# A change to a kernel

A Trainium2 kernel in Tile. Each change is traced through the code before it is run; then its result is given, and at the end why.

## The inputs

From the reference program:

~~~python
D_MODEL = 1024
BATCH = 1
SEQ = 256
DEPTH = 1
N_META = 16
CONV_CH = 512
CONV_KERNEL = 31
RWKV_WIDTH = 512
RWKV_HEAD = 64
RWKV_HEADS = RWKV_WIDTH // RWKV_HEAD
RANK_W = 64
RANK_A = 64
RANK_G = 128
N_BRANCH = 2
SHIFT_TOTAL = 3 * RWKV_WIDTH + RANK_W + RANK_A + RANK_G
IN_SPLITS = [CONV_CH, 2 * CONV_CH, 2 * CONV_CH + SHIFT_TOTAL]
IN_TOTAL = 2 * CONV_CH + SHIFT_TOTAL + N_BRANCH * D_MODEL
RWKV_SPLITS = [RWKV_WIDTH, 2 * RWKV_WIDTH, 3 * RWKV_WIDTH, 3 * RWKV_WIDTH + RANK_W, 3 * RWKV_WIDTH + RANK_W + RANK_A]
PEER_HEADS = 8
PEER_NKEYS = 128
PEER_EXPERTS = PEER_NKEYS * PEER_NKEYS
PEER_DHALF = 128
PEER_TOPK = 16
TOK_BLOCK = 256
RMS_EPS = 1e-6
LN_EPS = 1e-5
GN_EPS = 64e-5
DEPTH_2 = 2
N_MEM = 256
GLA_HEADS = 6
GLA_DK = 64
GLA_DV = 128
GLA_K = GLA_HEADS * GLA_DK
GLA_V = GLA_HEADS * GLA_DV
GLA_GATE_RANK = 16
GLA_TAU = 16.0
GLA_CHUNK = 64
SB_HEADS = 12
SB_DIM = 64
SB_W = SB_HEADS * SB_DIM
SB_BLOCK = 128
MEM_HEADS = 4
MEM_DIM = 64
PEER_KEYS = 128
def setup_inputs(seed=0):
    out = dict(first_inputs(seed))
    for name, value in second_inputs(seed + 1).items():
        if name != "x":
            out[name + "_2"] = value
    return out
def setup_inputs(seed=0):
    import zlib
    import numpy as np
    out = dict(_drawn_inputs(seed))
    spreads = {}
    factors = {'g_mix': 2.885,
     'conv_b': 2.915,
     'conv_ln_g': 3.823,
     'conv_ln_b': 3.883,
     'w_up': 6.371,
     'k_k': 3.321,
     'k_a': 2.985,
     'gn_g': 4.021,
     'gn_b': 4.138,
     'g_final': 4.083,
     'mem_2': 3.422,
     'a_b_gate_2': 4.829,
     'a_head_g_2': 4.441,
     'a_w_mem_kv_2': 3.774,
     'b_w_mem_kv_2': 4.361}
    for name, (base, spread) in spreads.items():
        noise = np.random.default_rng([zlib.crc32(name.encode()), seed]).standard_normal(out[name].shape)
        drawn = base * np.exp(spread * noise) if base else spread * noise
        out[name] = __import__('jax').numpy.asarray(drawn.astype(out[name].dtype))
    for name, factor in factors.items():
        out[name] = (out[name] * factor).astype(out[name].dtype)
    return out
~~~

## The kernel

This version passes the check below. Parts that the changes do not touch are left out, as marked.

~~~python
from contextlib import ExitStack, nullcontext
import concourse.bass as bass
import concourse.tile as tile
from concourse import mybir
F32 = mybir.dt.float32
F32R = mybir.dt.float32r
U32 = mybir.dt.uint32
I32 = mybir.dt.int32
AF = mybir.ActivationFunctionType
OP = mybir.AluOpType
AX = mybir.AxisListType
PSUM = bass.MemoryType.PSUM
TAIL = 3
# ... lines 14 to 29 left out
class Net:
    def __init__(self, ctx, nc, tc):
        self.nc, self.tc = nc, tc
        self.cst = ctx.enter_context(tc.tile_pool(name="cst", bufs=1))
        self.sp = ctx.enter_context(tc.tile_pool(name="sp", bufs=PARTS))
        self.xp = ctx.enter_context(tc.tile_pool(name="xp", bufs=1))
        self.ps = ctx.enter_context(tc.tile_pool(name="ps", bufs=2, space=PSUM))
        iota_i = self.sp.tile([128, 128], I32, tag="raw", name="iota_i", bufs=RAW)
        nc.gpsimd.iota(iota_i, pattern=[[1, 128]], base=0, channel_multiplier=0)
        self.iota = self.cst.tile([128, 128], F32, name="iota")
        nc.vector.tensor_copy(self.iota, iota_i)
        col_i = self.sp.tile([128, 1], I32, tag="raw", name="col_i", bufs=RAW)
        nc.gpsimd.iota(col_i, pattern=[[0, 1]], base=0, channel_multiplier=1)
        self.col = self.cst.tile([128, 1], F32, name="col")
        nc.vector.tensor_copy(self.col, col_i)
        self.ident = self.cst.tile([128, 128], F32, name="ident")
# ... lines 46 to 55 left out
    def stream(self, ap, n=1024):
        nc = self.nc
        raw = self.sp.tile([128, n], F32, tag="raw", name="raw", bufs=RAW)
        nc.sync.dma_start(raw, ap)
        hi = self.sp.tile([128, n], F32R, tag="hi", name="hi")
        lo = self.sp.tile([128, n], F32R, tag="lo", name="lo")
# ... lines 62 to 70 left out
        nc.vector.tensor_tensor(lo, src, hi.bitcast(F32), op=OP.subtract)
# ... lines 72 to 81 left out
    def proj_T(self, wblk, xh, xl, n):
        hi, lo = self.stream(wblk)
        pa = self.ps.tile([128, 512], F32, tag="a", name="pz", bufs=4)
        if self.mark is not None:
            self.mm8(pa[:, :n], hi, lo, xh, xl)
            return pa[:, :n]
        for c in range(8):
            s = slice(c * 128, c * 128 + 128)
            self.mm3(pa[:, :n], hi[:, s], lo[:, s], xh[:, c], xl[:, c], c == 0, c == 7)
        return pa[:, :n]
    def proj_T4(self, wblk, xh, xl):
        hi, lo = self.stream(wblk)
        pa = self.ps.tile([128, 2, 256], F32, tag="a", name="pz4", bufs=4)
        for j in range(2):
            for c in range(4):
                s = slice((j * 4 + c) * 128, (j * 4 + c) * 128 + 128)
                self.mm3(pa[:, j], hi[:, s], lo[:, s], xh[:, c], xl[:, c], c == 0, c == 3)
        return pa
    def proj_nat(self, wrows, xh, xl, order=None):
        order = order or range(wrows.shape[0])
        po = [self.ps.tile([128, 512], F32, tag="y", name="po", bufs=4) for i in range(4)]
        self.acc_nat(po, order, lambda c: (xh[:, c], xl[:, c], *self.stream(wrows[c])))
        return po
    def acc_nat(self, po, order, get):
# ... lines 106 to 108 left out
        def step(k, q, xh, xl, hi, lo):
# ... lines 110 to 112 left out
            mm(po[q], xh[:, ts], hi[:, h], start=f, stop=False)
            mm(po[q], xh[:, ts], lo[:, h], start=False, stop=False)
            mm(po[q], xl[:, ts], hi[:, h], start=False, stop=l)
# ... lines 116 to 120 left out
        for q in range(4):
            for i, o in enumerate(ops):
                step(nk - TAIL + i, q, *o)
    def rms_diag(self, pool, src, n):
        nc = self.nc
        st = pool.tile([128, 4], F32, tag="rs", name="rs", bufs=2)
        for i, x in enumerate(src):
            junk = pool.tile([128, x.shape[1]], F32, tag="junk", name="junk")
            nc.scalar.activation(junk[:n], x, AF.Square, accum_out=st[:n, i:i + 1])
        if len(src) == 2:
            nc.vector.tensor_tensor(st[:n, 0:1], st[:n, 0:1], st[:n, 1:2], op=OP.add)
        nc.scalar.activation(st[:n, 2:3], st[:n, 0:1], AF.Sqrt, scale=1.0 / 1024, bias=self.eps[RMS_EPS][:n])
        nc.vector.reciprocal(st[:n, 3:4], st[:n, 2:3])
        dg = pool.tile([128, 128], F32, tag="rdiag", name="rdiag", bufs=2)
        self.ready = nc.vector.tensor_scalar(dg[:n, :n], self.ident[:n, :n], st[:n, 3:4], None, op0=OP.mult)
        return st[:n, 3:4], dg[:n, :n]
    def to_xT(self, nat, xh, xl, col, diag=None, gvec=None, pool=None, n=128, halves=(0, 1), tag="a", defer=None):
        nc = self.nc
        for half in halves:
            pt = self.ps.tile([128, 4, 128], F32, tag=tag, name="ptr", bufs=4)
            for c in range(4):
                cc = half * 4 + c
                x = nat[:, cc * 128:cc * 128 + 128]
                if diag is None:
                    nc.tensor.transpose(pt[:, c, :n], x, self.ident[:n, :n])
                else:
                    nc.tensor.matmul(pt[:, c, :n], x, diag, start=True, stop=True)
            h = slice(half * 4, half * 4 + 4)
            src = pt[:, :, :n]
            if gvec is not None:
                xf = pool.tile([128, 4, 128], F32, tag="xf", name="xf", bufs=6)
                self.mark = nc.vector.tensor_tensor(xf[:, :, :n], src, gvec[:, h, None].to_broadcast([128, 4, n]),
                                                    op=OP.mult)
                src = xf[:, :, :n]
            hi, lo = xh[:, h, col:col + n], xl[:, h, col:col + n]
            if defer is None:
                self.split(hi, lo, src)
            else:
                nc.scalar.copy(hi, src)
                defer.append(lambda lo=lo, hi=hi, src=src: nc.vector.tensor_tensor(lo, src, hi.bitcast(F32),
# ... lines 161 to 207 stand in the diff
        V, S, PE = nc.vector, nc.scalar, nc.tensor
        NE = 0.60653065971263342
        with ExitStack() as ctx:
            mp = ctx.enter_context(tc.tile_pool(name="mp", bufs=1))
            vec = mp.tile([128, NV1], F32, name="vec")
            def vc(name, i=None):
                s = VO1[name]
                return vec[:, s] if i is None else vec[:, s.start + i:s.start + i + 1]
            xh = self.xp.tile([128, 8, 272], F32R, tag="xh", name="xh1")
            xl = self.xp.tile([128, 8, 272], F32R, tag="xl", name="xl1")
            with tc.tile_pool(name="st", bufs=1) as st:
                xs_ = []
                for tt in (1, 2, 0):
                    n = 16 if tt == 0 else 128
                    xi = st.tile([128, 1024], F32, tag="xi", name="xi", bufs=3)
                    nc.sync.dma_start(xi[:n], a["meta"] if tt == 0 else a["x"][tt * 128 - 128:tt * 128])
# ... lines 224 to 227 left out
                for tt, n, xi in xs_:
                    with tc.issue_after(self.ready.ins):
                        r, dg = self.rms_diag(st, [xi[:n]], n)
                        self.to_xT(xi[:n], xh, xl, 0 if tt == 0 else tt * 128 - 112, dg, vc("g_mix"), st, n=n,
# ... lines 232 to 235 left out
            cd = ctx.enter_context(tc.tile_pool(name="cd", bufs=1))
            f1x = ExitStack()
            f1 = f1x.enter_context(tc.tile_pool(name="f1", bufs=1))
            omu = f1.tile([128, 14], F32, name="omu")
            V.tensor_scalar(omu, vc("mu"), -1.0, 1.0, op0=OP.mult, op1=OP.add)
            zf = f1.tile([128, 14, 272], F32, name="zf")
            for n, i in enumerate((4, 5, 6, 7, 12, 13, 0, 1, 2, 3, 8, 9, 10, 11)):
                if n == PARTS:
                    self.mark = None
                pz = self.proj_T(a["w_in"][8 + i], xh, xl, 272)
                z = f1.tile([128, 273], F32, tag="z", name="z", bufs=3)
                nc.gpsimd.memset(z[:, 0:1], 0.0)
                S.copy(z[:, 1:], pz)
                S.activation(zf[:, i], pz, AF.Copy, scale=omu[:, i:i + 1])
                V.scalar_tensor_tensor(zf[:, i], z[:, 0:272], vc("mu", i), zf[:, i], op0=OP.mult, op1=OP.add)
            r_, k_, v_ = zf[:, 0:4], zf[:, 4:8], zf[:, 8:12]
# ... lines 252 to 254 left out
            V.tensor_scalar(h64s, m["h64"], 1.0 / 64, None, op0=OP.mult)
            on = mp.tile([128, 128], F32, name="on")
            nc.gpsimd.memset(on, 1.0 / 512)
            cu = cd.tile([128, 4, 302], F32, name="cu")
            nc.gpsimd.memset(cu[:, :, 0:30], 0.0)
            acc = mp.tile([128, 4, 256], F32, name="acc")
            def gate_proj(i):
                t = mp.tile([128, 256], F32, tag="gt", name="gt", bufs=2)
                S.copy(t, self.proj_T(a["w_in"][22 + i], xh[:, :, 16:], xl[:, :, 16:], 256))
# ... lines 264 to 267 left out
            def filler():
                for i in range(4):
                    pz = self.proj_T(a["w_in"][4 + i], xh, xl, 272)
                    S.activation(cu[:, i, 30:], pz, AF.Sigmoid)
                    yield
                    pz = self.proj_T(a["w_in"][i], xh, xl, 272)
                    V.tensor_tensor(cu[:, i, 30:], cu[:, i, 30:], pz, op=OP.mult)
                    yield
                for i in range(4):
                    for j in range(31):
                        V.scalar_tensor_tensor(acc[:, i], cu[:, i, 16 + j:272 + j], cw(j, i),
                                               acc[:, i] if j else vc("conv_b", i).to_broadcast([128, 256]),
                                               op0=OP.mult, op1=OP.add)
                        if j % 8 == 7:
                            yield
                    for q in (2 * i, 2 * i + 1):
                        gate_proj(q)
                        yield
                yield from conv_norm()
                for i in range(8, 16):
                    gate_proj(i)
                    yield
            def conv_norm():
                sq = cu.rearrange("p a t -> p (a t)")[:, :1024].rearrange("p (a t) -> p a t", a=4)
                pm = self.ps.tile([128, 512], F32, tag="y", name="pcm", bufs=4)
                for i in range(4):
                    PE.matmul(pm[:, :256], on, acc[:, i], start=i == 0, stop=i == 3)
                V.tensor_tensor(acc, acc, pm[:, None, :256].to_broadcast([128, 4, 256]), op=OP.subtract)
                S.activation(sq, acc, AF.Square)
                yield
                pm = self.ps.tile([128, 512], F32, tag="y", name="pcv", bufs=4)
                for i in range(4):
                    PE.matmul(pm[:, :256], on, sq[:, i], start=i == 0, stop=i == 3)
                rs = mp.tile([128, 256], F32, name="rsc")
                S.activation(rs, pm[:, :256], AF.Sqrt, bias=self.eps[LN_EPS])
                V.reciprocal(rs, rs)
                yield
                V.tensor_tensor(acc, acc, rs[:, None, :].to_broadcast([128, 4, 256]), op=OP.mult)
                for i in range(4):
                    S.activation(acc[:, i], acc[:, i], AF.Silu, scale=vc("conv_ln_g", i), bias=vc("conv_ln_b", i))
                yield
# ... lines 309 to 316 left out
            kk = f1.tile([128, 4, 272], F32, name="kk")
            sq = f1.tile([128, 4, 272], F32, tag="t1", name="sq", bufs=2)
            V.tensor_tensor(kk, k_, vc("k_k")[:, :, None].to_broadcast([128, 4, 272]), op=OP.mult)
            fl = lambda t: t.rearrange("p a t -> p (a t)")
            S.activation(fl(sq), fl(kk), AF.Square)
# ... lines 322 to 327 left out
            pt = self.ps.tile([128, 4, 128], F32, tag="y", name="pt8", bufs=4)
            for p in range(4):
                PE.transpose(pt[:8, p], hs[:, p], self.ident)
            S.copy(hsT[:8], pt[:8])
# ... lines 332 to 338 left out
            for p in range(4):
                pn = self.ps.tile([128, 512], F32, tag="y", name="pn", bufs=4)
                PE.matmul(pn[:, :272], hsT[:8, p], n8, start=True, stop=True)
                V.tensor_tensor(kk[:, p], kk[:, p], pn[:, :272], op=OP.mult)
# ... lines 343 to 347 left out
            F = {}
            for nme in ("ld", "av", "cs"):
                F[nme] = f1.tile([128, 4, 272], F32, name=nme)
            gg = mp.tile([128, 4, 256], F32, name="gg")
            for p in range(4):
                ps_ = slice(p * 128, p * 128 + 128)
                pw = self.ps.tile([128, 512], F32, tag="y", name="pw", bufs=4)
                PE.matmul(pw[:, :272], wu[0:64, ps_], tl[0:64], start=True, stop=True)
                S.activation(F["ld"][:, p], pw[:, :272], AF.Sigmoid, bias=vc("w0", p))
                pw = self.ps.tile([128, 512], F32, tag="y", name="pw", bufs=4)
                PE.matmul(pw[:, :272], wu[64:128, ps_], zf[64:128, 12], start=True, stop=True)
                S.activation(F["av"][:, p], pw[:, :272], AF.Sigmoid, bias=vc("a0", p))
            fill(1)
            V.tensor_scalar(fl(F["ld"]), fl(F["ld"]), -NE, None, op0=OP.mult)
            d0 = f1.tile([128, 272], F32, name="d0")
            nc.gpsimd.memset(d0, 1.0)
            nc.gpsimd.memset(d0[:, 0:1], 0.0)
            nc.gpsimd.memset(d0[:, 16:272].rearrange("p (n c) -> p n c", c=64)[:, :, 0], 0.0)
            for p in range(4):
                V.tensor_tensor_scan(F["cs"][:, p], d0, F["ld"][:, p], 0.0, op0=OP.mult, op1=OP.add)
            fill(1)
            k2 = f1.tile([128, 4, 272], F32, name="k2")
            V.scalar_tensor_tensor(k2, F["av"], -1.0, vc("k_a")[:, :, None].to_broadcast([128, 4, 272]),
                                   op0=OP.add, op1=OP.mult)
            V.scalar_tensor_tensor(fl(k2), fl(k2), 1.0, fl(k_), op0=OP.add, op1=OP.mult)
            bb = F["av"]
            V.tensor_tensor(fl(bb), fl(bb), fl(kk), op=OP.mult)
# ... lines 375 to 412 stand in the diff
            for p in range(4):
                V.scalar_tensor_tensor(rk[:, p], r_[:, p, 16:], vc("r_k", p), k2[:, p, 16:], op0=OP.mult, op1=OP.mult)
            for q in range(2):
                pb = self.ps.tile([128, 2, 256], F32, tag="y", name="pbon", bufs=4)
                for p in range(2):
                    PE.matmul(pb[:, p], m["h64"], rk[:, 2 * q + p], start=True, stop=True)
                V.tensor_tensor(bonus[:, 2 * q:2 * q + 2], pb, v_[:, 2 * q:2 * q + 2, 16:], op=OP.mult)
            for p in range(4):
                pw = self.ps.tile([128, 512], F32, tag="y", name="pw", bufs=4)
                PE.matmul(pw[:, :256], gu[:, p * 128:p * 128 + 128], sg, start=True, stop=True)
                S.copy(gg[:, p], pw[:, :256])
            fill(1)
            f1x.close()
# ... lines 426 to 566 stand in the diff
                while gens:
                    for g in list(gens):
                        try:
                            next(g)
                        except StopIteration:
                            gens.remove(g)
            st_ = {}
            def later(g, k):
                for _ in range(k):
                    yield
                yield from g
            lockstep(prepare(0), prepare(1), prepare(2), prepare(3))
            lockstep(sequence(0, 4, st_), later(prepare(4),6))
            lockstep(sequence(4, 5, st_))
            chx.close()
            if stop == "O":
                nc.sync.dma_start(a["dbg"], O)
                return
            tx = ctx.enter_context(tc.tile_pool(name="tx", bufs=1))
            for q in range(2):
                s2 = slice(2 * q, 2 * q + 2)
                pm = self.ps.tile([128, 2, 256], F32, tag="y", name="pgm", bufs=4)
                for p in range(2):
                    PE.matmul(pm[:, p], h64s, O[:, 2 * q + p], start=True, stop=True)
                V.tensor_tensor(O[:, s2], O[:, s2], pm, op=OP.subtract)
            so = tx.tile([128, 4, 256], F32, tag="sq", name="so", bufs=2)
            S.activation(so, O, AF.Square)
            pm = self.ps.tile([128, 512], F32, tag="y", name="pgv", bufs=4)
            for p in range(4):
                PE.matmul(pm[:8, :256], hs[:, p], so[:, p], start=p == 0, stop=p == 3)
            g8 = tx.tile([8, 256], F32, name="g8")
            S.activation(g8, pm[:8, :256], AF.Sqrt, scale=1.0 / 64, bias=self.eps[GN_EPS][:8])
            V.reciprocal(g8, g8)
            for q in range(2):
                s2 = slice(2 * q, 2 * q + 2)
                pm = self.ps.tile([128, 2, 256], F32, tag="y", name="pgr", bufs=4)
                for p in range(2):
                    PE.matmul(pm[:, p], hsT[:8, 2 * q + p], g8, start=True, stop=True)
                V.tensor_tensor(O[:, s2], O[:, s2], pm, op=OP.mult)
            for p in range(4):
                V.tensor_scalar(O[:, p], O[:, p], vc("gn_g", p), vc("gn_b", p), op0=OP.mult, op1=OP.add)
            V.tensor_tensor(O, O, bonus, op=OP.add)
            V.tensor_tensor(O, O, gg, op=OP.mult)
            oh, ol = (tx.tile([128, 4, 256], F32R, name="oy" + x) for x in "hl")
            self.split(oh, ol, O)
# ... lines 612 to 625 stand in the diff
                t = tx.tile([128, 2, 256], F32, tag="tg", name="tg", bufs=2)
                V.tensor_tensor(t, gb[:, s2], pz, op=OP.mult)
                V.tensor_tensor(ga[:, s2], ga[:, s2], t, op=OP.add)
                self.split(mh[:, s2], ml[:, s2], ga[:, s2])
            hx = []
            grow = self.rows(tx, a["g_ffn_row"], "g")
            for tt in range(2):
                h = tx.tile([128, 1024], F32, tag="h1t", name="h1t", bufs=2)
                nc.sync.dma_start(h, a["x"][tt * 128:tt * 128 + 128])
                hx.append(h)
            po = self.proj_nat(a["w_o"], mh, ml)
            self.add_rms(tx, hx, po, grow, xh_out, xl_out)
            for tt in range(2):
                nc.gpsimd.dma_start(a["h1"][tt * 128:tt * 128 + 128], hx[tt])
    def rows(self, pool, src, tag):
        t = pool.tile([128, 1024], F32, tag=tag, name="row" + tag)
        self.nc.gpsimd.dma_start(t, src.partition_broadcast(128))
# ... lines 643 to 650 left out
    def add_rms(self, pool, s, po, grow, xh, xl, norm=False):
        V = self.nc.vector
        late = []
        for tt in range(2):
            t = s[tt]
            H = [slice(i * 512, i * 512 + 512) for i in range(2)]
            for i in range(2):
                V.tensor_tensor(t[:, H[i]], t[:, H[i]], po[2 * tt + i], op=OP.add)
            r, dg = self.rms_diag(pool, [t[:, h] for h in H], 128)
            tg = pool.tile([128, 1024], F32, tag="tgr", name="tgr", bufs=2)
            for h in H:
                self.mark = V.tensor_tensor(tg[:, h], t[:, h], grow[:, h], op=OP.mult)
            if xh is not None:
# ... lines 664 to 669 left out
    def add_ln(self, pool, s, po, a, which, xh=None, xl=None, dst=None):
        nc, V = self.nc, self.nc.vector
# ... lines 672 to 674 left out
        H = [slice(i * 512, i * 512 + 512) for i in range(2)]
        late = []
        for tt in range(2):
            t = s[tt]
            st = pool.tile([128, 2, 6], F32, tag="lnst", name="lnst", bufs=2)
            mv = pool.tile([128, 4], F32, tag="lnmv", name="lnmv", bufs=2)
            for i, c in enumerate(H):
                V.scalar_tensor_tensor(t[:, c], t[:, c], ALPHA, po[2 * tt + i], op0=OP.mult, op1=OP.add)
                V.bn_stats(st[:, i], t[:, c])
            V.bn_aggr(mv[:, 0:2], st)
            nc.scalar.activation(mv[:, 2:3], mv[:, 1:2], AF.Sqrt, bias=self.eps[LN_EPS])
            for c in H:
                V.scalar_tensor_tensor(t[:, c], t[:, c], mv[:, 0:1], grow[:, c], op0=OP.subtract, op1=OP.mult)
            V.reciprocal(mv[:, 3:4], mv[:, 2:3])
            for i, c in enumerate(H):
                self.mark = V.scalar_tensor_tensor(t[:, c], t[:, c], mv[:, 3:4], brow[:, c], op0=OP.mult, op1=OP.add)
                if xh is not None:
                    self.to_xT(t, xh, xl, tt * 128, halves=(i,), tag="ay"[tt], defer=late)
                else:
                    nc.sync.dma_start(dst[tt * 128:tt * 128 + 128, c], t[:, c])
            if xh is not None and dst is not None:
                nc.gpsimd.dma_start(dst[tt * 128:tt * 128 + 128], t)
# ... lines 697 to 699 left out
    def mem_kv(self, mp, a, wk, wv):
        nc, S = self.nc, self.nc.scalar
        mh, ml = (mp.tile([128, 8, 256], F32R, name="mem" + x) for x in "hl")
        for i in range(2):
            raw = self.sp.tile([128, 4, 256], F32, tag="raw", name="memr", bufs=RAW)
            nc.sync.dma_start(raw, a["memT"][:, 4 * i:4 * i + 4])
            self.split(mh[:, 4 * i:4 * i + 4], ml[:, 4 * i:4 * i + 4], raw)
# ... lines 707 to 711 left out
        for c4 in range(2):
            hi, lo = self.stream(wv[c4])
# ... lines 714 to 722 left out
    def mem_attention(self, mp, kT, vm, qmT, fh, fl_):
        nc, V, S, PE = self.nc, self.nc.vector, self.nc.scalar, self.nc.tensor
        mT = mp.tile([128, 2, 256], F32, name="moT")
        pT = {(pr, h): mp.tile([128, 2, 256], F32, name=f"mpT{pr}{h}") for pr in range(2) for h in range(2)}
        def finish(pr, h, tt, e):
            ts = slice(tt * 128, tt * 128 + 128)
            pt = self.ps.tile([128, 2, 128], F32, tag="a", name="pmt", bufs=4)
# ... lines 730 to 733 left out
        for pr in range(2):
            for h in range(2):
                H = slice(h * 64, h * 64 + 64)
                for tt in range(2):
                    ts = slice(tt * 128, tt * 128 + 128)
                    pz = self.ps.tile([128, 512], F32, tag="a", name="pms", bufs=4)
                    PE.matmul(pz[:, :256], qmT[H, pr, ts], kT[H, pr], start=True, stop=True)
                    st = mp.tile([128, 4], F32, tag="mst", name="mst", bufs=2)
# ... lines 742 to 753 left out
        for pr in range(2):
            po = self.ps.tile([128, 512], F32, tag="a", name="pmo", bufs=4)
            for h in range(2):
                H = slice(h * 64, h * 64 + 64)
# ... lines 758 to 763 left out
    def proj_v(self, wrows, xh, xl, out, fill):
        po = [self.ps.tile([128, 512], F32, tag="y", name="po", bufs=4) for i in range(4)]
        for c in range(8):
            hi, lo = self.stream(wrows[c], 768)
# ... lines 768 to 779 left out
    def mixer_a(self, a, first, xh, xl, xh_out, xl_out, dst):
        nc, tc = self.nc, self.tc
        V, S, PE = nc.vector, nc.scalar, nc.tensor
        v2 = self.vec2
        with tc.tile_pool(name="fa", bufs=1) as fp, tc.tile_pool(name="mm", bufs=1) as mm, \
                tc.tile_pool(name="ma", bufs=1) as mp:
            W = a["a_w_inT"]
# ... lines 787 to 790 left out
            hi, lo = self.stream(a["a_w_glr"], 128)
# ... lines 792 to 822 left out
            E = mp.tile([128, 3, 3, 256], F32, name="E")
# ... lines 824 to 836 left out
            for p in range(3):
                pz = self.proj_T(W[p], xh, xl, 256)
                V.scalar_tensor_tensor(qd[:, p], pz, 0.125, E[:, 0, p], op0=OP.mult, op1=OP.mult)
                fill()
                pz = self.proj_T(W[3 + p], xh, xl, 256)
# ... lines 842 to 844 left out
            cm = mp.tile([128, 128], F32, name="cmask")
# ... lines 846 to 850 left out
            for hd in range(6):
                p, H = hd // 2, slice((hd % 2) * 64, (hd % 2) * 64 + 64)
# ... lines 853 to 858 left out
            for tt in range(2):
                pt = self.ps.tile([128, 3, 128], F32, tag="y", name="pkt", bufs=4)
# ... lines 861 to 864 left out
            for n in range(3):
                T = slice((n % 2) * 64, (n % 2) * 64 + 64)
                pd = self.ps.tile([128, 3, 128], F32, tag="y", name="pdu", bufs=4)
                for p in range(3):
                    for h in range(2):
                        H = slice(h * 64, h * 64 + 64)
# ... lines 871 to 880 left out
            for hd in range(6):
                p, H = hd // 2, slice((hd % 2) * 64, (hd % 2) * 64 + 64)
                po = self.ps.tile([128, 512], F32, tag="y", name="pgo", bufs=4)
# ... lines 884 to 913 left out
            po = self.proj_nat(a["a_w_out"], fh, fl_, (6, 7, 0, 1, 2, 3, 4, 5))
# ... lines 915 to 923 left out
    def mixer_b(self, a, first, xh, xl, xh_out, xl_out, dst):
        nc, tc = self.nc, self.tc
        V, S, PE = nc.vector, nc.scalar, nc.tensor
        with tc.tile_pool(name="fb", bufs=1) as fp, tc.tile_pool(name="mm", bufs=1) as mm, \
                tc.tile_pool(name="mb", bufs=1) as mp:
            W = a["b_wT"]
# ... lines 930 to 952 left out
            sp = mp.tile([128, 12, 384], F32, name="sp")
# ... lines 954 to 961 left out
            for p in range(6):
# ... lines 963 to 966 left out
                for j in range(2):
                    hd, H = 2 * p + j, slice(j * 64, j * 64 + 64)
                    pz = self.ps.tile([128, 512], F32, tag="y", name="psz", bufs=4)
# ... lines 970 to 976 left out
            for p in range(6):
                po = self.ps.tile([128, 512], F32, tag="y", name="pso", bufs=4)
                for j in range(2):
                    hd, H = 2 * p + j, slice(j * 64, j * 64 + 64)
# ... lines 981 to 996 left out
            po = self.proj_nat(a["b_w_out"], fh, fl_, (6, 7, 0, 1, 2, 3, 4, 5))
            self.add_ln(fp, res, po, a, (1, 0), xh_out, xl_out, dst)
    def peer(self, xh, xl, wq, skT, uT, v, rate=1.3, dve_a=2):
        nc, tc = self.nc, self.tc
        V = nc.vector
        NS = 88
        with ExitStack() as ctx:
            cp = ctx.enter_context(tc.tile_pool(name="cp", bufs=1))
            wp = ctx.enter_context(tc.tile_pool(name="wp", bufs=2))
            C = cp.tile([128, 128 * 256], F32, name="C")
            C3 = C.rearrange("p (b t) -> p b t", t=256)
            base = NS * 256
# ... lines 1009 to 1028 left out
                    A = wp.tile([128, 4, 128], F32, tag="A", name="A")
# ... lines 1030 to 1062 left out
                raw = self.sp.tile([128, 1024], F32, tag="raw", name="skr", bufs=RAW)
# ... lines 1064 to 1109 left out
                ch = wp.tile([128, 256], F32R, tag="ch", name="ch", bufs=TAIL)
# ... lines 1111 to 1127 left out
        V = self.nc.vector
# ... lines 1129 to 1139 left out
        V = nc.vector
# ... lines 1141 to 1146 left out
        for a0, a1, nb, o in ((0, 1, 16, 0), (1, 4, 8, 16), (4, 8, 4, 40), (8, 16, 1, 56)):
# ... lines 1148 to 1155 left out
        gt = pick[:, 2].rearrange("p (h k) -> p h k", k=16)
# ... lines 1157 to 1169 left out
        V.tensor_scalar(t, a, 8.0, 8.0, op0=OP.mult, op1=OP.add)
        V.scalar_tensor_tensor(t, a, 16.0, t, op0=OP.mult, op1=OP.min)
        V.tensor_scalar(u, a, 4.0, 24.0, op0=OP.mult, op1=OP.add)
        V.scalar_tensor_tensor(u, a, 48.0, u, op0=OP.add, op1=OP.min)
        V.tensor_tensor(t, t, u, op=OP.min)
        V.tensor_tensor(b, pf, t, op=OP.subtract)
# ... lines 1176 to 1190 left out
        V.tensor_reduce(sm, gt, axis=AX.X, op=OP.add)
        V.reciprocal(sm, sm)
        V.tensor_tensor(gt, gt, sm[:, :, None].to_broadcast([128, 8, 16]), op=OP.mult)
        pt = self.ps.tile([128, 512], F32, tag="y", name="pt", bufs=4)
# ... lines 1195 to 1213 left out
    src = {"g_mix": g("g_mix")[0], "g_ffn": g("g_ffn")[0], "conv_b": g("conv_b")[0], "conv_ln_g": g("conv_ln_g")[0],
           "conv_ln_b": g("conv_ln_b")[0], "mu": g("mu_shift")[0], "w0": g("w0")[0], "a0": g("a0")[0],
           "k_k": g("k_k")[0], "k_a": g("k_a")[0], "r_k": g("r_k")[0].reshape(-1), "gn_g": g("gn_g")[0],
           "gn_b": g("gn_b")[0], "conv_w": g("conv_w")[0].reshape(-1)}
    A = {}
# ... lines 1219 to 1231 left out
    src = {"b_gate": g("a_b_gate_2")[0], "head_g": g("a_head_g_2")[0].reshape(-1)}
# ... lines 1233 to 1261 left out
def build(nc, tc, a):
    with ExitStack() as ctx:
# ... lines 1264 to 1276 left out
        py = peer(0, x)
# ... lines 1278 to 1283 left out
        py = peer(1, y)
# ... lines 1285 to 1290 left out
        py = peer(2, y)
        with tc.tile_pool(name="fc", bufs=1) as fp:
# ... lines 1293 to 1307 left out
~~~

## The check

Each version is built for the chip and then run in the instruction-level simulator with its race detector on. The run must end, and the outputs must be finite and agree with the reference within bounds. A version can fail by a data race, a semaphore race, a deadlock, NaN or inf, wrong values, a read of memory that it has not written, or a refusal by the build. The simulator fills memory that was never written with NaN and refuses most reads of bytes that still belong to an earlier tile. Tile gives a tile its slot at its first write; tiles of one tag take their slots in the order in which the code first writes them, while other ready work may be reordered; a deadlock over slots is found when the kernel is built.

## Change 1, to the kernel above

~~~diff
--- before.py
+++ after.py
@@ -161,47 +161,36 @@
                                                                                    op=OP.subtract))
     def bmask(self, pool, tp):
         nc, V = self.nc, self.nc.vector
-        ci = tp.tile([128, 128], I32, name="ci")
+        ci = tp.tile([128, 64], I32, name="ci")
         pi = tp.tile([128, 1], I32, name="pi")
-        nc.gpsimd.iota(ci, pattern=[[1, 128]], base=0, channel_multiplier=0)
+        nc.gpsimd.iota(ci, pattern=[[1, 64]], base=0, channel_multiplier=0)
         nc.gpsimd.iota(pi, pattern=[[0, 1]], base=0, channel_multiplier=1)
-        x = tp.tile([128, 128], I32, name="xorm")
-        V.tensor_tensor(x, ci, pi.to_broadcast([128, 128]), op=OP.bitwise_xor)
-        sh = tp.tile([128, 128], I32, name="sh")
-        xf = tp.tile([128, 7, 128], F32, name="xfm")
-        for k in range(7):
+        V.tensor_scalar(pi, pi, 63, None, op0=OP.bitwise_and)
+        x = tp.tile([128, 64], I32, name="xorm")
+        V.tensor_tensor(x, ci, pi.to_broadcast([128, 64]), op=OP.bitwise_xor)
+        sh = tp.tile([128, 64], I32, name="sh")
+        xf = tp.tile([128, 6, 64], F32, name="xfm")
+        for k in range(6):
             V.tensor_scalar(sh, x, k, None, op0=OP.logical_shift_right)
             V.tensor_copy(xf[:, k], sh)
-        gt = tp.tile([128, 128], F32, name="gt")
-        lt = tp.tile([128, 128], F32, name="lt")
-        V.tensor_scalar(gt, self.iota, self.col, None, op0=OP.is_gt)
-        V.tensor_scalar(lt, self.iota, self.col, None, op0=OP.is_lt)
-        m = {}
-        def new(name, k, val, other):
-            t = pool.tile([128, 128], F32, name=name)
-            if other is None:
-                V.tensor_scalar(t, xf[:, k], float(val), None, op0=OP.is_equal)
-            else:
-                V.scalar_tensor_tensor(t, xf[:, k], float(val), other, op0=OP.is_equal, op1=OP.mult)
-            m[name] = t
-        for k in range(1, 6):
-            new(f"lo{k}", k, 1, lt)
-        new("up0", 0, 1, gt)
-        new("s64", 6, 0, gt)
-        new("s16", 4, 0, gt)
-        new("h64", 6, 0, None)
-        for name in ("c64", "e64"):
-            m[name] = pool.tile([128, 64], F32, name=name)
         cm = tp.tile([128, 1], F32, name="cm")
         V.tensor_scalar(cm, self.col, 64.0, -64.0, op0=OP.is_ge, op1=OP.mult)
         V.tensor_tensor(cm, cm, self.col, op=OP.add)
-        V.tensor_scalar(m["c64"], self.iota[:, :64], cm, None, op0=OP.is_ge)
-        V.tensor_scalar(m["e64"], self.iota[:, :64], cm, None, op0=OP.is_equal)
-        m["e16"] = pool.tile([128, 16], F32, name="e16")
-        c16 = tp.tile([128, 1], F32, name="c16")
-        V.tensor_scalar(c16, self.col, 16.0, -16.0, op0=OP.is_ge, op1=OP.mult)
-        V.tensor_tensor(c16, c16, self.col, op=OP.add)
-        V.tensor_scalar(m["e16"], self.iota[:, :16], c16, None, op0=OP.is_equal)
+        m = {}
+        for name, op in (("gt", OP.is_gt), ("ge", OP.is_ge), ("lt", OP.is_lt), ("eq", OP.is_equal)):
+            m[name] = pool.tile([128, 64], F32, name="m" + name)
+            V.tensor_scalar(m[name], self.iota[:, :64], cm, None, op0=op)
+        def new(name, k, val, other):
+            m[name] = pool.tile([128, 64], F32, name=name)
+            V.scalar_tensor_tensor(m[name], xf[:, k], float(val), other, op0=OP.is_equal, op1=OP.mult)
+        for k in range(1, 6):
+            new(f"lo{k}", k, 1, m["lt"])
+        new("up0", 0, 1, m["gt"])
+        m["h64"] = pool.tile([128, 128], F32, name="h64")
+        hc = tp.tile([128, 128], F32, name="hc")
+        V.tensor_scalar(hc, self.iota, 64.0, None, op0=OP.is_ge)
+        V.tensor_scalar(cm, self.col, 64.0, None, op0=OP.is_ge)
+        V.tensor_scalar(m["h64"], hc, cm, None, op0=OP.is_equal)
         return m
     def block1(self, a, xh_out, xl_out, stop=None):
         nc, tc = self.nc, self.tc
@@ -375,38 +364,30 @@
             fill(1)
             cs, ld = F["cs"], F["ld"]
             xs = lambda t: t[:, :, 16:272].rearrange("p a (n c) -> p a n c", c=64)
-            bd, bm = {}, {}
-            for nme in ("bb", "kb", "kr", "vv"):
-                bd[nme] = cd.tile([128, 4, 4, 2, 64], F32, tag="bd_" + nme, name="bd_" + nme)
-                bm[nme] = cd.tile([128, 4, 2, 16], F32, name="bm_" + nme)
-                nc.gpsimd.memset(bd[nme], 0.0)
-                nc.gpsimd.memset(bm[nme], 0.0)
             H = (slice(0, 64), slice(64, 128))
-            def bdmul(nme, x, e):
-                for h in range(2):
-                    V.tensor_tensor(bm[nme][H[h], :, h], x[H[h], :, 0:16], e[H[h], :, 0:16], op=OP.mult)
-                    V.tensor_tensor(bd[nme][H[h], :, :, h], xs(x)[H[h]], xs(e)[H[h]], op=OP.mult)
-            KR = cd.tile([128, 4, 4, 2, 64], F32, name="KR")
+            op_ = {}
+            for nme in ("bb", "kb", "vv", "kk", "rr"):
+                op_[nme] = cd.tile([128, 4, 5, 64], F32, tag="op_" + nme, name="op_" + nme)
+                nc.gpsimd.memset(op_[nme][:, :, 0, 0:48], 0.0)
+            def prod(nme, x, e):
+                V.tensor_tensor(op_[nme][:, :, 0, 48:], x[:, :, 0:16], e[:, :, 0:16], op=OP.mult)
+                V.tensor_tensor(op_[nme][:, :, 1:], xs(x), xs(e), op=OP.mult)
             V.tensor_tensor(fl(ld), fl(cs), fl(ld), op=OP.subtract)
             S.activation(fl(ld), fl(ld), AF.Exp)
             E = f1.tile([128, 4, 272], F32, tag="t1", name="E", bufs=2)
             S.activation(fl(E), fl(cs), AF.Exp, scale=-1.0)
-            KM = cd.tile([128, 4, 16], F32, name="KM")
-            V.tensor_tensor(KM, kk[:, :, 0:16], ld[:, :, 0:16], op=OP.mult)
-            V.tensor_tensor(KR[:, :, :, 0], xs(kk), xs(ld), op=OP.mult)
-            bdmul("bb", bb, E)
+            prod("kk", kk, ld)
+            prod("bb", bb, E)
             fill(1)
-            bdmul("kb", k2, E)
+            prod("kb", k2, E)
             E = f1.tile([128, 4, 272], F32, tag="t1", name="E", bufs=2)
             S.activation(fl(E), fl(cs), AF.Exp)
-            V.tensor_tensor(KR[:, :, :, 1], xs(r_), xs(E), op=OP.mult)
+            V.tensor_tensor(op_["rr"][:, :, 1:], xs(r_), xs(E), op=OP.mult)
             Pc = cd.tile([128, 4, 5], F32, name="Pc")
             V.tensor_copy(Pc[:, :, 0:1], E[:, :, 15:16])
             V.tensor_copy(Pc[:, :, 1:5], xs(E)[:, :, :, 63])
-            for h in range(2):
-                S.copy(bm["vv"][H[h], :, h], v_[H[h], :, 0:16])
-                S.copy(bd["vv"][H[h], :, :, h], xs(v_)[H[h]])
-                S.copy(bd["kr"][H[h], :, :, h], KR[H[h], :, :, 0])
+            S.copy(op_["vv"][:, :, 0, 48:], v_[:, :, 0:16])
+            S.copy(op_["vv"][:, :, 1:], xs(v_))
             fill(1)
             bonus = mp.tile([128, 4, 256], F32, name="bonus")
             rk = f1.tile([128, 4, 256], F32, tag="t1", name="rk", bufs=2)
@@ -426,141 +407,92 @@
             chx = ExitStack()
             ch = chx.enter_context(tc.tile_pool(name="ch", bufs=1))
             O = mp.tile([128, 4, 256], F32, name="O")
-            chunks = [None, 0, 1, 2, 3]
             pre = {}
-            zb = {}
-            for nme, nb in (("Vb", 3), ("Ub", 1), ("Tb", 1)):
-                zb[nme] = [ch.tile([128, 4, 2, 64], F32, name=f"{nme}{i}") for i in range(nb)]
-                for t in zb[nme]:
-                    nc.gpsimd.memset(t, 0.0)
-            def halves(dst, src, scale=None):
-                for h in range(2):
-                    if scale is None:
-                        S.copy(dst[H[h], :, h], src[H[h]])
-                    else:
-                        S.activation(dst[H[h], :, h], src[H[h]], AF.Copy, scale=scale)
+            bc4 = lambda t: t[:, None].to_broadcast([128, 4, 64])
+            def tiles(out, *terms):
+                n = len(terms)
+                for p in range(4):
+                    for i, (l, r) in enumerate(terms):
+                        for h in H:
+                            rr = r[h] if len(r.shape) == 2 else r[h, p]
+                            PE.matmul(out[h, p], l[h, p], rr, start=i == 0, stop=i == n - 1)
+            def yp(nm):
+                return self.ps.tile([128, 4, 64], F32, tag="y", name="yp" + nm, bufs=4)
             def prepare(ci):
-                n = chunks[ci]
-                C_ = 16 if n is None else 64
-                R = 2 * C_
                 nm = f"c{ci}"
-                bdn = lambda x: (bm[x].rearrange("p a h c -> p a (h c)") if n is None
-                                 else bd[x][:, :, n].rearrange("p a h c -> p a (h c)"))
-                h4 = lambda t: t[:R, :R].rearrange("p (h c) -> p h c", h=2)[:, None].to_broadcast([R, 4, 2, C_])
-                eC = m["e16" if n is None else "e64"][:R]
-                bc = lambda t: t[:, :, None, :].to_broadcast([R, 4, 2, C_])
-                v4 = lambda t: t.rearrange("p a (h c) -> p a h c", h=2)
-                rw = lambda tag, w, bufs=2: ch.tile([R, 4, w], F32, tag=tag + ("m" if n is None else ""), name=tag + nm,
-                                                    bufs=1 if n is None else bufs)
-                yp = lambda w: self.ps.tile([128, 4, w], F32, tag="y", name="yp" + nm, bufs=4)
+                rw = lambda tag, bufs=3: ch.tile([128, 4, 64], F32, tag=tag, name=tag + nm, bufs=bufs)
                 D = {}
-                kr = KM if n is None else KR[:, :, n].rearrange("p a x c -> p a (x c)")
-                W_ = C_ if n is None else R
+                o = {x: t[:, :, ci] for x, t in op_.items()}
                 for x, out in (("bb", "A"), ("kb", "Lk")):
-                    pl = yp(128)
-                    for p in range(4):
-                        PE.matmul(pl[:R, p, :W_], bdn(x)[:, p], kr[:, p], start=True, stop=True)
-                    t = rw(out, R, 3)
-                    V.tensor_tensor(v4(t), bc(pl[:R, :, :C_]), h4(m["s16" if n is None else "s64"]), op=OP.mult)
-                    D[out] = t
-                    if n is not None:
-                        t = rw("Ar" + x, C_, 3)
-                        V.tensor_tensor(t, pl[:R, :, 64:], m["c64"][:, None, :].to_broadcast([R, 4, 64]), op=OP.mult)
-                        D["Ar" + x] = t
+                    pl = yp(nm)
+                    tiles(pl, (o[x], o["kk"]))
+                    D[out] = rw(out)
+                    V.tensor_tensor(D[out], pl, bc4(m["gt"]), op=OP.mult)
+                    if ci:
+                        pl = yp(nm)
+                        tiles(pl, (o[x], o["rr"]))
+                        D["Ar" + x] = rw("Ar" + x)
+                        V.tensor_tensor(D["Ar" + x], pl, bc4(m["ge"]), op=OP.mult)
                     yield
                 A = D["A"]
-                W = rw("W", R, 3)
-                V.tensor_tensor(W, A, m["up0"][:R, None, :R].to_broadcast([R, 4, R]), op=OP.mult)
-                V.tensor_tensor(W, self.ident[:R, None, :R].to_broadcast([R, 4, R]), W, op=OP.subtract)
+                W = rw("W")
+                V.tensor_tensor(W, A, bc4(m["up0"]), op=OP.mult)
+                V.tensor_tensor(W, bc4(m["eq"]), W, op=OP.subtract)
                 yield
-                nl = 3 if n is None else 5
-                for k in range(1, nl + 1):
-                    pm = yp(64)
-                    for p in range(4):
-                        PE.matmul(pm[:R, p, :C_], W[:, p], eC, start=True, stop=True)
-                    M = rw("M", C_, 3)
-                    S.copy(M, pm[:R, :, :C_])
+                for k in range(1, 6 if ci else 4):
+                    pm = yp(nm)
+                    tiles(pm, (W, m["eq"]))
+                    M = rw("M")
+                    S.copy(M, pm)
                     yield
-                    pz = yp(64)
-                    for p in range(4):
-                        PE.matmul(pz[:R, p, :C_], A[:, p], M[:, p], start=True, stop=True)
-                    Zb = rw("Zb", R, 3)
-                    V.tensor_tensor(v4(Zb), bc(pz[:R, :, :C_]), h4(m[f"lo{k}"]), op=OP.mult)
+                    pz = yp(nm)
+                    tiles(pz, (A, M))
+                    Zb = rw("Zb")
+                    V.tensor_tensor(Zb, pz, bc4(m[f"lo{k}"]), op=OP.mult)
                     yield
-                    pw = yp(128)
-                    for p in range(4):
-                        PE.matmul(pw[:R, p, :R], Zb[:, p], W[:, p], start=True, stop=True)
-                    V.tensor_tensor(W, W, pw[:R, :, :R], op=OP.subtract)
+                    pw = yp(nm)
+                    tiles(pw, (Zb, W))
+                    V.tensor_tensor(W, W, pw, op=OP.subtract)
                     yield
                 D["W"] = W
-                for x in ("bb", "kb"):
-                    pt = yp(128)
-                    for p in range(4):
-                        PE.transpose(pt[:R, p], bdn(x)[:, p], self.ident)
-                    t = rw("T" + x, 128, 3)
-                    S.copy(t, pt[:R])
-                    D["T" + x] = t
+                for x in ("bb", "kb", "vv"):
+                    pt = yp(nm)
+                    tiles(pt, (o[x], m["eq"]))
+                    D["T" + x] = rw("T" + x)
+                    S.copy(D["T" + x], pt)
                     yield
-                pt = yp(64)
-                for p in range(4):
-                    PE.matmul(pt[:R, p], bdn("vv")[:, p], m["e64"], start=True, stop=True)
-                D["Vs"] = rw("Vs", 64, 3)
-                S.copy(D["Vs"], pt[:R])
-                if n is not None:
-                    D["Vb"] = zb["Vb"][ci % 3]
-                    halves(D["Vb"], pt)
                 pre[ci] = D
-                yield
             def sequence(first, last, st):
-                f2 = lambda t: t.rearrange("p a h c -> p a (h c)")
                 for ci in range(first, last):
-                    D, n = pre[ci], chunks[ci]
-                    C_ = 16 if n is None else 64
-                    R = 2 * C_
+                    D = pre[ci]
+                    o = {x: t[:, :, ci] for x, t in op_.items()}
                     nm = f"s{ci}"
-                    yp = lambda: self.ps.tile([128, 4, 64], F32, tag="y", name="ys" + nm, bufs=4)
-                    py_ = yp()
-                    for p in range(4):
-                        PE.matmul(py_[:R, p], D["Lk"][:, p], D["Vs"][:, p], start=True, stop=n is None)
-                        if n is not None:
-                            PE.matmul(py_[:R, p], f2(bd["kr"][:, p, n:n + 1])[:, 0], st["T"][:, p],
-                                      start=False, stop=True)
-                    Y = ch.tile([R, 4, 64], F32, tag="Y", name="Y" + nm, bufs=2)
-                    S.copy(Y, py_[:R])
+                    py_ = yp(nm)
+                    tiles(py_, (D["Lk"], D["Tvv"]), *([(o["kk"], st["T"])] if ci else []))
+                    Y = ch.tile([128, 4, 64], F32, tag="Y", name="Y" + nm, bufs=2)
+                    S.copy(Y, py_)
                     yield
-                    pu = yp()
-                    for p in range(4):
-                        PE.matmul(pu[:R, p], D["W"][:, p], Y[:, p], start=True, stop=True)
-                    U = ch.tile([R, 4, 64], F32, tag="U", name="U" + nm, bufs=2)
-                    V.tensor_scalar(U, pu[:R], -1.0, None, op0=OP.mult)
-                    if n is not None:
-                        Ub = zb["Ub"][0]
-                        halves(Ub, pu, -1.0)
+                    pu = yp(nm)
+                    tiles(pu, (D["W"], Y))
+                    U = ch.tile([128, 4, 64], F32, tag="U", name="U" + nm, bufs=2)
+                    V.tensor_scalar(U, pu, -1.0, None, op0=OP.mult)
                     yield
                     Tn = None
-                    if n != 3:
-                        pt = yp()
-                        for p in range(4):
-                            PE.matmul(pt[:, p], D["Tbb"][:, p], U[:, p], start=True, stop=False)
-                            PE.matmul(pt[:, p], D["Tkb"][:, p], D["Vs"][:, p], start=False, stop=True)
+                    if ci != 4:
+                        pt = yp(nm)
+                        tiles(pt, (D["Tbb"], U), (D["Tkb"], D["Tvv"]))
                         Tn = ch.tile([128, 4, 64], F32, tag="Ts", name="T" + nm, bufs=2)
                         pcb = Pc[:, :, ci:ci + 1].to_broadcast([128, 4, 64])
-                        if n is None:
+                        if ci == 0:
                             V.tensor_tensor(Tn, pt, pcb, op=OP.mult)
                         else:
                             V.tensor_tensor(Tn, st["T"], pt, op=OP.add)
                             V.tensor_tensor(Tn, Tn, pcb, op=OP.mult)
-                    if n is not None:
-                        po = yp()
-                        for p in range(4):
-                            PE.matmul(po[:, p], f2(st["Tb"])[:, p], KR[:, p, n, 1], start=True, stop=False)
-                            PE.matmul(po[:, p], f2(Ub)[:, p], D["Arbb"][:, p], start=False, stop=False)
-                            PE.matmul(po[:, p], f2(D["Vb"])[:, p], D["Arkb"][:, p], start=False, stop=True)
-                        S.copy(O[:, :, n * 64:n * 64 + 64], po)
-                    if n != 3:
-                        st["T"] = Tn
-                        st["Tb"] = zb["Tb"][0]
-                        halves(st["Tb"], Tn)
+                    if ci:
+                        po = yp(nm)
+                        tiles(po, (st["T"], o["rr"]), (U, D["Arbb"]), (D["Tvv"], D["Arkb"]))
+                        S.copy(O[:, :, ci * 64 - 64:ci * 64], po)
+                    st["T"] = Tn
                     yield
             def lockstep(*gens):
                 gens = list(gens)
@@ -612,14 +544,14 @@
             fill(100)
             ch_, cl_ = (tx.tile([128, 4, 256], F32R, name="cy" + x) for x in "hl")
             self.split(ch_, cl_, acc)
-            ga, gb = (cd.tile([128, 8, 256], F32, tag=t, name="gate") for t in ("bd_vv", "bd_kr"))
+            ga, gb = (cd.tile([128, 8, 256], F32, tag=t, name="gate") for t in ("op_vv", "op_kk"))
             for i, g in enumerate((ga, gb)):
                 nc.sync.dma_start(g, gates[:, 8 * i:8 * i + 8])
                 S.activation(g, g, AF.Sigmoid)
             for q in range(4):
                 pz = self.proj_T4(a["w_conv_out"][q], ch_, cl_)
                 V.tensor_tensor(ga[:, 2 * q:2 * q + 2], ga[:, 2 * q:2 * q + 2], pz, op=OP.mult)
-            mh, ml = (cd.tile([128, 8, 256], F32R, tag=t, name="mx") for t in ("bd_bb", "bd_kb"))
+            mh, ml = (cd.tile([128, 8, 256], F32R, tag=t, name="mx") for t in ("op_bb", "op_kb"))
             for q in range(4):
                 s2 = slice(2 * q, 2 * q + 2)
                 pz = self.proj_T4(a["w_rwkv_out"][q], oh, ol)
~~~

### Trace

1. Hunks in order.
- `bmask`: `ci`, `xorm`, `sh` shrink to 64 columns and `xf` to `[128, 6, 64]`. `pi` is masked with 63 in place. The masks become `gt/ge/lt/eq`, `lo1..lo5`, `up0` at `[128, 64]`, with `h64` at `[128, 128]`.
- Operand setup: the block-diagonal `bd/bm` and the dense `KR/KM` become five compact `op_` tiles `[128, 4, 5, 64]` in pool `cd`, with tags `op_*`.
- Chunk code: `tiles` issues 64x64 matmuls on two halves of the partitions. `rw` becomes one `[128, 4, 64]` shape with `bufs=3` for every chunk. The `zb` tiles and `halves` go, and `sequence` is rewritten.
- Gates and mix: the tags `bd_vv, bd_kr, bd_bb, bd_kb` become `op_vv, op_kk, op_bb, op_kb`.

2. Are the masks right? `cm` is col mod 64. `gt` is iota > col mod 64, which is old `s64` folded to one head; `ge` is old `c64` and `eq` is old `e64`. With `pi & 63`, the xor lies in 0..63, so `x >> k == 1` for k=5 means that bit 5 differs and the higher bits agree. k stops at 5 and `xf` has six planes. `h64` compares (iota>=64) with (col>=64), which gives the two 64-blocks. `cm` is rewritten only after its four compares, a WAR dependency that Tile tracks. The tile names are `mgt`, `mge` and so on, so they do not meet `gate_proj`'s tag `gt`. The masks hold.

3. Is any byte of `op_` read before it is written? For `bb, kb, vv, kk`, slot 0 has columns 0:48 from the memset and 48:64 from `prod` or `S.copy`; slots 1..4 are written whole. `op_["rr"]` slot 0, columns 48:64, is never written. Its readers are `tiles(pl, (o[x], o["rr"]))` under `if ci:` and the `po` product under `if ci:`, both at ci>=1. Nothing reads the hole.

4. Is the algebra kept? At ci=0 the 16 meta tokens sit at positions 48..63, where bits 4 and 5 are constant. Levels k=1..3 therefore close the inverse there, and the zero positions leave W as the identity. `Tbb` is `o["bb"]` transposed through `eq`, tokens by channels. State T is `Tbb^T U + Tkb^T V`, scaled by `Pc[:, :, ci]`. `po` reads `st["T"]` before `st["T"] = Tn`. `O[:, :, ci*64-64:ci*64]` gives 0:64 at ci=1 and 192:256 at ci=4. The values would agree.

5. Are the PSUM groups sound? `tiles` finishes all terms of one p before the next p. Within a p the two halves write partitions 0..63 and 64..127, which are different quadrants, so a `start` in one half clears no bits of the other. Earlier p columns lose their bits but not their data, and are not accumulated again. The two halves are different row tiles writing one bank. The Trainium skill (PSUM) measures the collision for one bank x quadrant, and separately quotes the vendor's guide that different row tiles must not access one bank at the same time. Here the column tiles differ too, so the quadrants are disjoint. This stays a possible bank conflict and is not certain.

6. Do the slots in `ch` suffice? The call is `lockstep(prepare(0), prepare(1), prepare(2), prepare(3))`, four chunks interleaved round by round, with `sequence(0, 4, st_)` only afterwards. Before the change chunk 0 used its own tags (`tag + "m"`, one buffer) and chunks 1, 2, 3 filled the three slots. Now `ch.tile([128, 4, 64], F32, tag=tag, ..., bufs=3)` puts chunk 0 into the same tags. Tag `A` has first writes A0, A1, A2, A3 in round 1 on three slots, so A3 waits until A0 is released.

7. When is A0 released? Its readers are the `W` product, and `tiles(pz, (A, M))` at k=1, 2, 3 of `prepare(0)`. Can these run while A3 waits? The rounds after the first two are:
- Round 3: W0, W1, W2, W3.
- Round 4 (k=1): pm0/M0, pm1/M1, pm2/M2, pm3/M3.
- Round 5: pz0/Zb0, pz1/Zb1 and so on.

All `yp` tiles share PSUM tag `y`, four slots, first written in code order. pz0 comes after pm3 in that order. pm3 is `tiles(pm, (W, m["eq"]))` of chunk 3, so it needs W3. W3 is written by `V.tensor_tensor(W, A, bc4(m["up0"]), ...)` with A = A3. The cycle is: A3's slot waits for A0's readers, including pz0; pz0's first write comes after pm3's; pm3 waits for W3; W3 waits for A3.

8. Could work outside these tags break the cycle? Tile may move other ready work ahead, but not a later tile of tag `y` before pm3. Chunk 0's pz0 needs such a slot, so reordering does not help.

9. Is there a second cycle that leaves A aside? W3 needs a slot from W0, W1 or W2, in tag order W0. W0's last reader is `tiles(pu, (D["W"], Y))` in `sequence(0)`. That needs the finished W0, thus chunk 0's M at k=2. In tag `M` that tile follows M3 at k=1, which reads pm3 and so W3. The cycle closes again. Likewise Lk3 needs Lk0's slot, and Lk0 is read only by `sequence(0)`'s `py_`. Its source `pl` meanwhile keeps a `y` slot, as does the `pl` of A3, so PSUM tightens as well.

10. Does the second call matter? `later(prepare(4),6)` beside `sequence(0, 4, st_)` would recycle chunk 1's slots as the sequence releases them, but the schedule never arrives there. The `Ts`, `Y` and `U` tags have two slots for at most two live tiles, which is enough.

11. Space and late tags: each `op_` tile is 5120 bytes a partition, raised to 8192 on four tags by `gate` and `mx`, the size of the old `bd` tiles. `KR`, `KM`, `bm_*` and the `zb` tiles are gone, so no shortage of space comes first. The `gate` and `mx` tiles take their tags after the last sequence reader.

12. Weighing. The slot cycle of steps 6, 7 and 9 holds on every schedule that keeps the tag order, and is met when the kernel is built. The row-tile question of step 5 is only possible and needs a run. The forecast is a deadlock over slots: four chunks are prepared in lockstep on tags of three buffers.

Verdict before the run: it deadlocks (chance of passing: 4 in 100).

### Result

The version deadlocked.

~~~text
DeadlockException: Deadlock detected!
Tile Ac3_1193 (needed by I-1194, InstTensorTensor from kernel.py::430) is waiting for a slot of tag 'A' of pool 'ch' (bufs=3); all of that tag's slots are held by Ac0_1138, Ac1_1149, Ac2_1171.
Tile Lkc3_1270 (needed by I-1271, InstTensorTensor from kernel.py::430) is waiting for a slot of tag 'Lk' of pool 'ch' (bufs=3); all of that tag's slots are held by Lkc0_1215, Lkc1_1226, Lkc2_1248.
Tile gate_3332 (needed by I-3334, InstDMACopy from kernel.py::549) is waiting for a slot of tag 'op_vv' of pool 'cd' (bufs=1); all of that tag's slots are held by op_vv_978.
Tile hi_3436 (needed by I-3438, InstTensorCopy from kernel.py::62) is waiting for a slot of tag 'hi' (without tag= or offset=, a tile's tag is its name) of pool 'sp' (bufs=3); all of that tag's slots are held by hi_3340, hi_3372, hi_3404.
Tile gate_3333 (needed by I-3336, InstDMACopy from kernel.py::549) is waiting for a slot of tag 'op_kk' of pool 'cd' (bufs=1); all of that tag's slots are held by op_kk_980.
Tile raw_3576 (needed by I-3577, InstDMACopy from kernel.py::59) is waiting for a slot of tag 'raw' (without tag= or offset=, a tile's tag is its name) of pool 'sp' (bufs=4); all of that tag's slots are held by raw_3434, raw_3468, raw_3504, raw_3540.
If the tiles on a line above must be live at the same time, raise bufs= for their tag or give some of them another tag.
  line 1236, in kernel: with tile.TileContext(nc) as tc:
~~~

## Trying a fix

Step 6 found it: Ac3_1193 waits on tag 'A' with bufs=3, held by Ac0_1138, Ac1_1149 and Ac2_1171. Step 9 covers Lkc3_1270 behind Lkc0_1215, Lkc1_1226 and Lkc2_1248. The repair must give every rw tag a fourth slot.

~~~diff
--- before.py
+++ after.py
@@ -421,5 +421,5 @@
             def prepare(ci):
                 nm = f"c{ci}"
-                rw = lambda tag, bufs=3: ch.tile([128, 4, 64], F32, tag=tag, name=tag + nm, bufs=bufs)
+                rw = lambda tag, bufs=4: ch.tile([128, 4, 64], F32, tag=tag, name=tag + nm, bufs=bufs)
                 D = {}
                 o = {x: t[:, :, ci] for x, t in op_.items()}
~~~

Four slots hold chunks 0 to 3. Chunk 4 reuses slots whose readers in `prepare(0)` to `prepare(3)` or `sequence(0, 4, st_)` come earlier in the code, so no cycle remains. The ten tags rise from 30 to 40 KiB a partition, less than the old wider tiles took. The risk is what the deadlock hid: the two row tiles of step 5 in one bank, or a value error in the folded masks. Their quadrants are disjoint, so a pass is likely. Chance of passing: 82 in 100.

The patched version passed the check.

The pass confirms that a fourth slot ends the wait and that the folded masks agree with the reference; the patched version was not run on a chip. The patch cures the fault and costs 10 KiB a partition in pool `ch`. The cause's "must give every rw tag a fourth slot" is too wide: `Arbb` and `Arkb` are made under `if ci:`, so chunks 1 to 3 fit in three. That `lambda` alone needed mending.

## Why change 1 failed

The rule that decides the case stands in the check: tiles of one tag are first written in the order in which the code writes them. A slot is therefore of no help if the reader that frees it stands, in that order, behind work that needs the tile waiting for the slot. Before the change `tag + ("m" if n is None else "")` gave chunk 0 tags of its own, which left three slots for chunks 1, 2 and 3.

On a chip. The build stops while the instructions are being ordered, so no program exists and nothing reaches a chip.

The trace in hindsight. Step 6 decided it, step 7 closed the cycle through tag `y`, and step 9 added the `Lk` wait. By the code, step 4's formula for T is incomplete: at ci 1 to 3 `V.tensor_tensor(Tn, st["T"], pt, op=OP.add)` adds the old state before the scaling by `Pc`. The sizes in step 11 hold when recounted. Step 9's cycle over `W` is not named in the message and remains reasoning from the code. Step 5's doubt about two row tiles in one bank is not settled: the patched version keeps the same `tiles` code and passed in the simulator, which does not show what a chip would do.

To carry over. When a change merges tags that kept one interleaved chunk apart from the others, count the chunks run in lockstep whose tiles are live together against `bufs`. If there are more such tiles than slots, check whether the reader that frees a slot comes, in tag order, after work that needs the waiting tile.
